# A change to a kernel

A Trainium2 kernel in Tile for eight cores. Each change is traced through the code before it is run; then its result is given, and at the end why.

## The inputs

From the reference program:

~~~python
D_MODEL = 1024
BATCH = 1
SEQ = 1024
DEPTH = 1
CHUNK = 64
Q_BLOCK = 128
ATT_WIDTH = D_MODEL // 2
N_DIFF_HEADS = 4
DIFF_HEAD_DIM = ATT_WIDTH // (2 * N_DIFF_HEADS)
GMLP_WIDTH = D_MODEL - ATT_WIDTH
N_GMLP_GROUPS = 4
GMLP_GROUP_DIM = GMLP_WIDTH // N_GMLP_GROUPS
GMLP_CHUNK = 128
IN_WIDTH = 3 * ATT_WIDTH + 2 * GMLP_WIDTH
D_FF = 2816
CONV_WIDTH = 3
ROPE_THETA = 10000.0
LN_EPS = 1e-5
DEEPNORM_ALPHA = (2 * DEPTH) ** 0.25
DEEPNORM_BETA = (8 * DEPTH) ** -0.25
kernel_name = "hybrid_diffattn_gmlp_convffn_deepnorm"
_first_inputs = setup_float32
_narrow_inputs = setup_float32
~~~

The reference program's inputs, by name, type and shape, before any split over the cores:

~~~text
x: bfloat16 [1, 1024, 1024]
w_in: bfloat16 [1, 1024, 2560]
lambda_q1: bfloat16 [1, 64]
lambda_k1: bfloat16 [1, 64]
lambda_q2: bfloat16 [1, 64]
lambda_k2: bfloat16 [1, 64]
subln_g: bfloat16 [1, 128]
gmlp_ln_g: bfloat16 [1, 512]
gmlp_ln_b: bfloat16 [1, 512]
w_spatial: bfloat16 [1, 4, 128, 128]
b_spatial: bfloat16 [1, 4, 128]
w_out: bfloat16 [1, 1024, 1024]
ln1_g: bfloat16 [1, 1024]
ln1_b: bfloat16 [1, 1024]
w_gate: bfloat16 [1, 1024, 2816]
w_up: bfloat16 [1, 1024, 2816]
conv_w: bfloat16 [1, 3, 2816]
conv_b: bfloat16 [1, 2816]
w_down: bfloat16 [1, 2816, 1024]
ln2_g: bfloat16 [1, 1024]
ln2_b: bfloat16 [1, 1024]
~~~

## The kernel

This version passes the check below.

~~~python
import math
import numpy as np
import ml_dtypes
import concourse.bass as bass
from concourse import mybir
from concourse.replica_groups import get_cc_xor_peer_info
F32 = mybir.dt.float32
BF = mybir.dt.bfloat16
ACT = mybir.ActivationFunctionType
ALU = mybir.AluOpType
AX = mybir.AxisListType
ALPHA = 2.0 ** 0.25
LAMBDA_INIT = 0.8 - 0.6 * math.exp(-0.3 * 0)
EPS = 1e-5
ALL8 = ("core_a", "core_b", "hbm")
GROUPS = [list(range(8))]
NEG = -1e30
def input_shard_spec():
    return {
        "x": (None, ALL8, None),
        "w_gate": (None, None, ALL8),
        "w_up": (None, None, ALL8),
        "conv_w": (None, None, ALL8),
        "conv_b": (None, ALL8),
    }
def _bf(a):
    return np.ascontiguousarray(np.asarray(a, dtype=np.float32).astype(ml_dtypes.bfloat16))
def _tables():
    pos = np.arange(1024, dtype=np.float64)
    inv = 1.0 / (10000.0 ** (np.arange(0, 64, 2, dtype=np.float64) / 64))
    ang = pos[None, :] * inv[:, None]
    cos = np.cos(ang)
    sin = np.sin(ang)
    trig = np.stack([cos, sin], axis=1)
    ident = np.eye(128)
    rot = np.zeros((64, 64))
    for j in range(32):
        rot[j + 32, j] = -1.0
        rot[j, j + 32] = 1.0
    sc = np.ones((1, 128))
    sc[0, :64] = 0.125
    big_r = np.zeros((128, 128))
    big_r[:64, :64] = rot
    big_r[64:, 64:] = rot
    tri = np.triu(np.ones((128, 128)))
    mats = np.stack([ident * sc, big_r * sc, tri], axis=1)
    hi = _bf(ALPHA * ident)
    lo = _bf(ALPHA * ident - hi.astype(np.float64))
    return _bf(trig), _bf(ident), _bf(mats), np.ascontiguousarray(np.stack([hi, lo], axis=1))
def kernel(tc, ins, outs):
    nc = tc.nc
    out = outs[0]
    trig_np, id_np, mats_np, al_np = _tables()
    al_d = nc.inline_tensor(al_np, name="al_const")
    trig_d = nc.inline_tensor(trig_np, name="trig_const")
    id_d = nc.inline_tensor(id_np, name="id_const")
    mats_d = nc.inline_tensor(mats_np, name="mats_const")
    E = mybir.EngineType
    x = ins["x"][0]
    w_in = ins["w_in"][0]
    pid = nc.sync.partition_id()
    head = pid // 2
    def after(later, earlier, sync=True):
        tc.add_manual_dep(later.ins, earlier.ins.name, mybir.DependencyInfo(
            mybir.DependencyClass.Sync if sync else mybir.DependencyClass.NoSync, mybir.DependencyReason.DATA), reason="order")
    with tc.sbuf_pool(name="sb", bufs=1) as pool, tc.sbuf_pool(name="wk", bufs=2) as work, \
            tc.psum_pool(name="pa", bufs=2) as pa, tc.psum_pool(name="pb", bufs=4) as pb, \
            tc.manual_schedule(engines={E.PE, E.Activation, E.DVE, E.SP, E.Pool}):
        def bank(name, dt=F32, shape=None):
            return pb.tile(shape or [128, 512], dt, name=name, tag="B")
        def wide(name):
            return pa.tile([128, 1024], F32, name=name, tag="A")
        NP, KP = 4, 2
        ident = pool.tile([128, 128], BF, name="ident")
        nc.scalar.dma_start(out=ident[:], in_=id_d[:, :])
        mats = pool.tile([128, 3, 128], BF, name="mats")
        nc.scalar.dma_start(out=mats[:], in_=mats_d[:, :, :])
        nc.scalar.preload_act_table_set("natural_log_exp_and_others")
        x_own = pool.tile([128, 1024], BF, name="x_own")
        nc.sync.dma_start(out=x_own[:], in_=x[:, :])
        w_qk = pool.tile([128, 8, 128], BF, name="w_qk")
        w_v = pool.tile([128, 8, 128], BF, name="w_v")
        trig = pool.tile([128, 2, 1024], BF, name="trig")
        nc.sync.dma_start(out=w_qk[:, :, 0:64], in_=w_in[:, bass.ds(pid * 64, 64)].rearrange("(k p) c -> p k c", p=128))
        nc.sync.dma_start(out=w_qk[:, :, 64:128], in_=w_in[:, bass.ds(pid * 64 + 512, 64)].rearrange("(k p) c -> p k c", p=128))
        nc.sync.dma_start(out=trig[0:32], in_=trig_d[:, :, :])
        vec = pool.tile([29, 128], BF, name="vec")
        nc.vector.memset(vec[:], 0.0)
        CB = 16
        nc.sync.dma_start(out=vec[0:8, :], in_=ins["ln1_g"][0].rearrange("(k p) -> k p", p=128))
        nc.sync.dma_start(out=vec[8:16, :], in_=ins["ln1_b"][0].rearrange("(k p) -> k p", p=128))
        for ft, n in ((0, 128), (1, 128), (2, 96)):
            nc.sync.dma_start(out=vec[CB + 3 * ft:CB + 3 + 3 * ft, 0:n], in_=ins["conv_w"][0, :, ft * 128:ft * 128 + n])
        nc.sync.dma_start(out=vec[CB + 9:CB + 11, :], in_=ins["conv_b"][0, 0:256].rearrange("(t f) -> t f", f=128))
        nc.sync.dma_start(out=vec[CB + 11:CB + 12, 0:96], in_=ins["conv_b"][0:1, 256:352])
        nc.sync.dma_start(out=vec[28:29, :], in_=ins["subln_g"][0:1, :])
        w_zb = [pool.tile([128, 8, 512], BF, name=f"w_zb{h}", tag=f"w_zb{h}") for h in range(2)]
        al_id = pool.tile([128, 2, 128], BF, name="al_id")
        w_sp = pool.tile([128, 4, 128], BF, name="w_sp")
        bs_row = pool.tile([1, 512], BF, name="bs_row")
        lg_bc = pool.tile([128, 512], BF, name="lg_bc")
        lb_bc = pool.tile([128, 512], BF, name="lb_bc")
        gated = []
        def load_zb(h):
            return nc.sync.dma_start(out=w_zb[h][:],
                                     in_=w_in[:, 1536 + h * 512:2048 + h * 512].rearrange("(k p) c -> p k c", p=128))
        gated.append(nc.sync.dma_start(out=w_v[:], in_=w_in[:, bass.ds(head * 128 + 1024, 128)].rearrange("(k p) c -> p k c", p=128)))
        load_zb(1)
        nc.sync.dma_start(out=w_sp[:], in_=ins["w_spatial"][0].rearrange("g t s -> t g s"))
        nc.sync.dma_start(out=bs_row[:], in_=ins["b_spatial"].rearrange("o g t -> o (g t)"))
        load_zb(0)
        nc.sync.dma_start(out=al_id[:], in_=al_d[:, :, :])
        nc.sync.dma_start(out=lg_bc[:], in_=ins["gmlp_ln_g"][0:1, :].broadcast_to([128, 512]))
        nc.sync.dma_start(out=lb_bc[:], in_=ins["gmlp_ln_b"][0:1, :].broadcast_to([128, 512]))
        w_o = pool.tile([128, 8, 1024], BF, name="w_o")
        for h in (1, 0):
            nc.sync.dma_start(out=w_o[:, 4 * h:4 * h + 4, :],
                              in_=ins["w_out"][0, 512 * h:512 * h + 512, :].rearrange("(k p) c -> p k c", p=128))
        w_g = pool.tile([128, 8, 352], BF, name="w_g")
        w_u = pool.tile([128, 8, 352], BF, name="w_u")
        zero = pool.tile([128, 512], BF, name="zero")
        nc.vector.memset(zero[:], 0.0)
        neghalf = pool.tile([128, 4], F32, name="neghalf")
        nc.vector.memset(neghalf[:], -0.5)
        negm = pool.tile([128, 8, 128], BF, name="negm")
        nc.vector.memset(negm[:], 0.0)
        v_aug = pool.tile([128, 8, 129], BF, name="v_aug")
        nc.vector.memset(v_aug[:, :, 128:129], 1.0)
        eps = pool.tile([128, 1], F32, name="eps")
        nc.vector.memset(eps[:], EPS)
        ones = pool.tile([128, 128], BF, name="ones")
        nc.vector.memset(ones[:], 1.0)
        qk_aug = pool.tile([128, 2, 1024], BF, name="qk_aug")
        qv = qk_aug[96:97, 0, :].rearrange("p (b c) -> p b c", c=128)
        kv = qk_aug[96:97, 1, :].rearrange("p (b c) -> p b c", c=128)
        o_send = pool.tile([128, 8, 128], BF, name="o_send")
        o_recv = pool.tile([128, 8, 128], BF, name="o_recv")
        x1T_send = pool.tile([128, 8, 128], BF, name="x1T_send")
        KORD = (0, 1, 4, 5, 2, 3, 6, 7)
        h_send = [pool.tile([128, 1024], BF, name=f"h_send{i}") for i in range(3)]
        h_recv = [pool.tile([128, 8, 128], BF, name=f"h_recv{i}") for i in range(3)]
        y_send = pool.tile([128, 1024], BF, name="y_send")
        xT = pool.tile([128, NP, 8, KP, 128], BF, name="xT", tag="xT")
        lamv = pool.tile([128, 4, 64], BF, name="lamv")
        xoT = pool.tile([128, 8, 128], BF, name="xoT")
        pT = pool.tile([128, 8, 1024], BF, name="pT", tag="pT")
        with tc.collective(replica_groups=GROUPS, sems=NP + 1, shared_outs=[xT[:], o_recv[:]]) as cc:
            def warm(n):
                wm = wide("warm")
                for i in range(n):
                    nc.tensor.matmul(wm[:, 0:512], zero[:, 0:128], zero[:], start=True, stop=True)
            warm(4)
            for i in range(NP):
                tp = bank("tp", BF, [128, KP, 128])
                for n in range(KP):
                    k = i * KP + n
                    nc.tensor.transpose(tp[:, n, :], x_own[:, k * 128:k * 128 + 128], ident[:])
                dst = xoT[:, i * KP:i * KP + KP, :]
                if i % 2 == 0:
                    nc.vector.tensor_copy(dst, tp[:])
                else:
                    nc.scalar.copy(dst, tp[:])
                inc = cc.remote_dma_broadcast_einops(xT[:, i], dst, remote_sem=cc.sems[i], repeat="R p k f -> S p R k f")
                cc.wait_inc(cc.sems[i], inc, acquire=[xT[:, i]])
            warm(11)
            nc.vector.tensor_copy(trig[32:64], trig[0:32])
            nc.vector.tensor_copy(trig[64:128], trig[0:64])
            nc.gpsimd.memset(qk_aug[64:97, :, :], 0.0)
            nc.gpsimd.memset(qk_aug[64:65, 1, :], 1.0)
            nc.gpsimd.memset(qv[:, :, 0:64], NEG)
            nc.gpsimd.memset(kv[:, :, 64:128], 1.0)
            for i, n in enumerate(["lambda_q1", "lambda_k1", "lambda_q2", "lambda_k2"]):
                nc.gpsimd.dma_start(out=lamv[:, i, :], in_=ins[n][0:1, :].broadcast_to([128, 64]))
            nc.gpsimd.memset(h_send[2][96:128, :], 0.0)
            def turn(h, qk_ps):
                cs = slice(h * 512, h * 512 + 512)
                qk_sb = work.tile([128, 512], BF, name="qk_sb")
                nc.scalar.copy(qk_sb[:], qk_ps[:])
                qa = work.tile([128, 512], BF, name="qa")
                qb = work.tile([128, 512], BF, name="qb")
                nc.vector.tensor_tensor(qa[:], qk_sb[:], trig[:, 0, cs], ALU.mult)
                nc.vector.tensor_tensor(qb[:], qk_sb[:], trig[:, 1, cs], ALU.mult)
                return qa, qb
            def turn_mm(ab):
                rp = bank("rp")
                for n in range(2):
                    nc.tensor.matmul(rp[:], mats[:, n, :], ab[n][:], start=(n == 0), stop=(n == 1))
                return rp
            v_todo = [(rb, k) for rb in range(8) for k in range(8)]
            v_ps = []
            def v_proj(count):
                for _ in range(min(count, len(v_todo))):
                    rb, k = v_todo.pop(0)
                    if rb % 4 == 0 and k == 0:
                        v_ps.append(bank("v_ps"))
                    o = rb % 4 * 128
                    nc.tensor.matmul(v_ps[-1][:, o:o + 128], xT[:, k // KP, rb, k % KP, :], w_v[:, k, :],
                                     start=(k == 0), stop=(k == 7))
            def v_copy(h):
                nc.scalar.copy(v_aug[:, 4 * h:4 * h + 4, 0:128], v_ps[h][:].rearrange("p (b c) -> p b c", b=4))
            def scores(i, s_ps, o):
                qs = slice(i * 128, i * 128 + 128)
                for c0 in range(0, i * 128, 512):
                    c1 = min(c0 + 512, i * 128)
                    nc.tensor.matmul(s_ps[:, o + c0:o + c1], qk_aug[0:65, 0, qs], qk_aug[0:65, 1, c0:c1], start=True, stop=True)
                nc.tensor.matmul(s_ps[:, o + i * 128:o + i * 128 + 128], qk_aug[0:97, 0, qs], qk_aug[0:97, 1, qs], start=True, stop=True)
            def row_max(i, s_ps, o):
                nc.vector.tensor_reduce(negm[:, i, 64:65], s_ps[:, o:o + i * 128 + 128], AX.X, ALU.max, negate=True)
            def put_max(i0, i1):
                m_ps = bank("m_ps")
                for i in range(i0, i1):
                    nc.tensor.matmul(m_ps[:, (i - i0) * 128:(i - i0) * 128 + 128], negm[:, i, :], ident[:], start=True, stop=True)
                nc.scalar.copy(qk_aug[64:65, 0, i0 * 128:i1 * 128], m_ps[64:65, 0:(i1 - i0) * 128])
            def s_mm(js, i0, i1):
                st = bank("st_ps")
                o = 0
                for j in js:
                    ks = slice(j * 128, j * 128 + 128)
                    q0 = max(j, i0) * 128
                    if j >= i0:
                        nc.tensor.matmul(st[:, o:o + 128], qk_aug[0:97, 1, ks], qk_aug[0:97, 0, ks], start=True, stop=True)
                        o += 128
                        q0 += 128
                    w = i1 * 128 - q0
                    if w:
                        nc.tensor.matmul(st[:, o:o + w], qk_aug[0:65, 1, ks], qk_aug[0:65, 0, q0:i1 * 128], start=True, stop=True)
                        o += w
                return st
            def s_exp(js, i0, i1, st):
                if js[-1] <= i0 and len(js) > 1:
                    w = (i1 - i0) * 128
                    nc.scalar.activation(pT[:, js[0]:js[-1] + 1, i0 * 128:i1 * 128],
                                         st[:, 0:len(js) * w].rearrange("p (j q) -> p j q", q=w), ACT.Exp)
                    return
                o = 0
                for j in js:
                    q0 = max(j, i0) * 128
                    w = i1 * 128 - q0
                    nc.scalar.activation(pT[:, j, q0:i1 * 128], st[:, o:o + w], ACT.Exp)
                    o += w
            def probs(js, i0, i1):
                s_exp(js, i0, i1, s_mm(js, i0, i1))
            rec = pool.tile([128, 8], F32, name="rec")
            def attend_mm(o_ps, i, js):
                for j in js:
                    nc.tensor.matmul(o_ps[:, i % 2, 0:129], pT[:, j, i * 128:i * 128 + 128], v_aug[:, j, :],
                                     start=(j == 0), stop=(j == i))
            def attend(i0):
                o_ps = (o_w[:, i0 * 128:i0 * 128 + 512] if i0 % 4 == 0 else bank("o_b")[:]).rearrange("p (n c) -> p n c", n=2)
                for i in (i0, i0 + 1):
                    attend_mm(o_ps, i, range(i + 1))
                attend_out(o_ps, i0)
            def attend_out(o_ps, i0):
                nc.vector.reciprocal(rec[:, i0:i0 + 2], o_ps[:, :, 128])
                nc.vector.tensor_tensor(o_send[:, i0:i0 + 2, :], o_ps[:, :, 0:128],
                                        rec[:, i0:i0 + 2].unsqueeze(2).broadcast_to([128, 2, 128]), ALU.mult)
            lp = pool.tile([128, 2, 64], F32, name="lp")
            ls = pool.tile([128, 2], F32, name="ls")
            le = pool.tile([128, 2], F32, name="le")
            nlam = pool.tile([128, 1], F32, name="nlam")
            qk_ps = [bank("qk0"), bank("qk1")]
            for p in range(NP):
                for h in range(2):
                    for n in range(KP):
                        k = p * KP + n
                        m = nc.tensor.matmul(qk_ps[h][:], w_qk[:, k, :], xT[:, p, 4 * h:4 * h + 4, n, :], start=(k == 0), stop=(k == 7))
                        if p == 0 and h == 0 and n == 0:
                            after(gated[0], m)
                if p < NP - 1:
                    warm(2)
            ab = [turn(0, qk_ps[0]), turn(1, qk_ps[1])]
            warm(2)
            v_proj(5)
            rp = [turn_mm(ab[0])]
            v_proj(4)
            rp.append(turn_mm(ab[1]))
            for t in range(2):
                nc.scalar.copy(qk_aug[0:64, t, 0:512], rp[0][64 * t:64 * t + 64, :])
            nc.vector.tensor_copy(qk_aug[0:64, 0, 512:1024], rp[1][0:64, :])
            nc.scalar.copy(qk_aug[0:64, 1, 512:1024], rp[1][64:128, :])
            v_proj(8)
            s01, s3, s2 = wide("s01"), wide("s3"), bank("s2")
            scores(0, s01, 0)
            scores(1, s01, 512)
            scores(3, s3, 0)
            scores(2, s2, 0)
            row_max(0, s01, 0)
            row_max(1, s01, 512)
            row_max(3, s3, 0)
            row_max(2, s2, 0)
            def score_max(i):
                sw = wide("s_w")
                scores(i, sw, 0)
                row_max(i, sw, 0)
            v_proj(8)
            score_max(4)
            v_proj(4)
            put_max(0, 4)
            score_max(5)
            v_proj(3)
            st = [s_mm([0], 0, 4), s_mm([1, 3], 0, 4)]
            s_exp([0], 0, 4, st[0])
            s_exp([1, 3], 0, 4, st[1])
            score_max(6)
            probs([2], 0, 4)
            v_proj(8)
            put_max(4, 6)
            score_max(7)
            probs([0, 1], 4, 6)
            probs([2, 3], 4, 6)
            nc.vector.tensor_tensor(lp[:], lamv[:, 0::2, :], lamv[:, 1::2, :], ALU.mult)
            nc.vector.tensor_reduce(ls[:], lp[:], AX.X, ALU.add)
            v_proj(14)
            put_max(6, 8)
            probs([4, 5], 4, 6)
            v_copy(0)
            probs([0, 1], 6, 8)
            v_proj(64)
            o_w = wide("o_w")
            attend(0)
            probs([2, 3], 6, 8)
            attend(2)
            v_copy(1)
            probs([4, 5], 6, 8)
            probs([6, 7], 6, 8)
            nc.scalar.activation(le[:], ls[:], ACT.Exp)
            attend(4)
            nc.vector.tensor_tensor(nlam[:], le[:, 1:2], le[:, 0:1], ALU.subtract)
            nc.vector.tensor_scalar(nlam[:], nlam[:], -LAMBDA_INIT, None, ALU.add)
            o_x = wide("o_x")[:].rearrange("p (n c) -> p n c", n=2)
            wsT = pool.tile([128, 4, 128], BF, name="wsT")
            tpw = bank("tpw", BF, [128, 4, 128])
            for g in range(4):
                nc.tensor.transpose(tpw[:, g, :], w_sp[:, g, :], ident[:])
            vec_ps = bank("vec_ps", BF, [128, 64])
            nc.tensor.transpose(vec_ps[:, 0:29], vec[:], ident[0:29, 0:29])
            attend_mm(o_x, 6, range(4))
            attend_mm(o_x, 7, range(4))
            attend_mm(o_x, 6, range(4, 7))
            attend_mm(o_x, 7, range(4, 8))
            attend_out(o_x, 6)
            nc.vector.tensor_tensor(wsT[:], tpw[:], mats[:, 2, :].unsqueeze(1).broadcast_to([128, 4, 128]), ALU.mult)
            cols = pool.tile([128, 29], F32, name="cols")
            nc.vector.tensor_copy(cols[:], vec_ps[:, 0:29])
            sub_g = pool.tile([128, 1], F32, name="sub_g")
            nc.vector.tensor_scalar(sub_g[:], cols[:, 28:29], 1.0 - LAMBDA_INIT, None, ALU.mult)
            zg = wide("zg")
            zu = wide("zu")
            def g_mm(k0, k1):
                for k in range(k0, k1):
                    nc.tensor.matmul(zg[:, 0:512], xoT[:, k, :], w_zb[1][:, k, :], start=(k == 0), stop=(k == 7))
            def u_mm(g):
                for k in range(8):
                    nc.tensor.matmul(zu[:, g * 128:g * 128 + 128], w_zb[0][:, k, g * 128:g * 128 + 128], xoT[:, k, :],
                                     start=(k == 0), stop=(k == 7))
            inc = cc.remote_dma_broadcast_einops(o_recv[:], o_send[:], remote_sem=cc.sems[NP], rearrange="R p S f -> S p R f")
            o_trig = cc.last_trigger
            cc.wait_inc(cc.sems[NP], inc, acquire=[o_recv[:]])
            g_mm(0, 8)
            nc.scalar.preload_act_table_set("gelu_and_others")
            for g in range(4):
                u_mm(g)
            vg = pool.tile([128, 512], F32, name="vg")
            nc.scalar.activation(vg[:], zg[:, 0:512], ACT.Gelu)
            uT = pool.tile([128, 512], BF, name="uT")
            nc.scalar.activation(uT[:], zu[:, 0:512], ACT.Gelu)
            nc.scalar.preload_act_table_set("natural_log_exp_and_others")
        d = nc.sync.dma_start(out=w_g[:], in_=ins["w_gate"][0].rearrange("(k p) c -> p k c", p=128))
        after(d, o_trig)
        nc.sync.dma_start(out=w_u[:], in_=ins["w_up"][0].rearrange("(k p) c -> p k c", p=128))
        bc = {}
        for n in ("ln1_g", "ln1_b", "ln2_g", "ln2_b"):
            bc[n] = pool.tile([128, 1024], BF, name=n + "_bc")
            nc.sync.dma_start(out=bc[n][:], in_=ins[n][0:1, :].broadcast_to([128, 1024]))
        x1T = pool.tile([128, NP, 8, KP, 128], BF, name="x1T", tag="xT")
        w_d2 = pool.tile([96, 8, 1024], BF, name="w_d2", tag="pT")
        w_d = pool.tile([128, 8, 2, 1024], BF, name="w_d")
        wd_src = ins["w_down"][0].rearrange("(r f) d -> r f d", r=8)
        with tc.collective(replica_groups=GROUPS, sems=NP + 3, shared_outs=[x1T[:], *[t[:] for t in h_recv]]) as cc:
            sems = list(cc.sems)
            catT = pool.tile([128, 8, 128], BF, name="catT")
            sg6 = pool.tile([128, 4, 6], F32, name="sg6")
            mv = pool.tile([128, 4, 2], F32, name="mv")
            rs = pool.tile([128, 4], F32, name="rs")
            for g in range(4):
                nc.vector.bn_stats(sg6[:, g, :], vg[:, g * 128:g * 128 + 128])
            for g in range(4):
                nc.vector.bn_aggr(mv[:, g, :], sg6[:, g, :])
            nc.gpsimd.tensor_scalar(rs[:], mv[:, :, 1], EPS, None, ALU.add)
            nc.gpsimd.tensor_tensor(rs[:], rs[:], neghalf[:], ALU.pow)
            mixs = [bank("mix0"), bank("mix1")]
            for h in range(2):
                for n in range(2):
                    nc.tensor.matmul(mixs[h][:], al_id[:, n, :], x_own[:, h * 512:h * 512 + 512], start=(n == 0), stop=False)
            def mix_mm(h, k, last=False):
                nc.tensor.matmul(mixs[h][:], catT[:, k, :], w_o[:, k, h * 512:h * 512 + 512], start=False, stop=last)
            vn = pool.tile([128, 4, 128], BF, name="vn")
            od = pool.tile([128, 4, 128], F32, name="od")
            sq = pool.tile([128, 4, 128], BF, name="sq")
            ss = pool.tile([128, 4], F32, name="ss")
            for e in range(2):
                nc.vector.scalar_tensor_tensor(od[:, 2 * e:2 * e + 2, :], o_recv[:, 4 * e + 1:4 * e + 4:2, :], nlam[:],
                                               o_recv[:, 4 * e:4 * e + 3:2, :], ALU.mult, ALU.add)
            for g in range(4):
                nc.vector.scalar_tensor_tensor(sq[:, g, :], od[:, g, :], 1.0, od[:, g, :], ALU.mult, ALU.mult, accum_out=ss[:, g:g + 1])
            nc.scalar.activation(ss[:], ss[:], ACT.Ln, bias=eps[:], scale=1.0 / 128)
            nc.scalar.activation(ss[:], ss[:], ACT.Exp, scale=-0.5)
            for g in range(4):
                nc.vector.tensor_scalar(vn[:, g, :], vg[:, g * 128:g * 128 + 128], mv[:, g, 0:1], rs[:, g:g + 1],
                                        ALU.subtract, ALU.mult)
            odn = pool.tile([128, 4, 128], BF, name="odn")
            for g in range(4):
                if g % 2 == 0:
                    nc.vector.tensor_scalar(odn[:, g, :], od[:, g, :], ss[:, g:g + 1], None, ALU.mult)
                else:
                    nc.scalar.activation(odn[:, g, :], od[:, g, :], ACT.Copy, scale=ss[:, g:g + 1])
            warm(7)
            tpa = [bank("tpa0", BF, [128, 2, 128]), bank("tpa1", BF, [128, 2, 128])]
            for g in (0, 2, 1, 3):
                nc.tensor.transpose(tpa[g // 2][:, g % 2, :], odn[:, g, :], ident[:])
            nc.scalar.activation(catT[:, 0:2, :], tpa[0][:], ACT.Copy, scale=sub_g[:])
            nc.scalar.activation(catT[:, 2:4, :], tpa[1][:], ACT.Copy, scale=sub_g[:])
            vnf = vn[:].rearrange("p g d -> p (g d)")
            nc.vector.tensor_tensor(vnf, vnf, lg_bc[:], ALU.mult)
            nc.vector.tensor_tensor(vnf, vnf, lb_bc[:], ALU.add)
            for k in range(4):
                mix_mm(0, k)
            gate = bank("gate")
            for g in range(4):
                gs = slice(g * 128, g * 128 + 128)
                nc.tensor.matmul(gate[:, gs], vn[:, g, :], wsT[:, g, :], start=True, stop=False)
                nc.tensor.matmul(gate[:, gs], ones[0:1, :], bs_row[:, gs], start=False, stop=True)
            for k in range(4):
                mix_mm(1, k)
            warm(2)
            nc.vector.tensor_tensor(catT[:, 4:8, :].rearrange("p g t -> p (g t)"), gate[:], uT[:], ALU.mult)
            for h in range(2):
                for k in range(4, 8):
                    mix_mm(h, k, k == 7)
            warm(6)
            def stats(acc, name):
                s6 = pool.tile([128, 2, 6], F32, name=name + "_s6")
                m2 = pool.tile([128, 2], F32, name=name + "_m2")
                for h in range(2):
                    nc.vector.bn_stats(s6[:, h, :], acc[h][:])
                nc.vector.bn_aggr(m2[:], s6[:])
                rst = pool.tile([128, 1], F32, name=name + "_rst")
                nc.scalar.activation(rst[:], m2[:, 1:2], ACT.Ln, bias=eps[:])
                nc.scalar.activation(rst[:], rst[:], ACT.Exp, scale=-0.5)
                return m2, rst
            m1, rst1 = stats(mixs, "l1")
            nb = pool.tile([128, 1], F32, name="nb")
            nc.vector.scalar_tensor_tensor(nb[:], m1[:, 0:1], -1.0, rst1[:], ALU.mult, ALU.mult)
            xn = pool.tile([128, 1024], BF, name="xn")
            for e in range(2):
                es = slice(e * 256, e * 256 + 256)
                fs = slice(512 + e * 256, 768 + e * 256)
                nc.vector.tensor_scalar(xn[:, es], mixs[0][:, es], m1[:, 0:1], rst1[:], ALU.subtract, ALU.mult)
                nc.scalar.activation(xn[:, fs], mixs[1][:, es], ACT.Identity, bias=nb[:], scale=rst1[:])
            tpx = []
            for i in range(NP):
                tpx.append(bank("tpx", BF, [128, KP, 128]))
                for n in range(KP):
                    k = KORD[i * KP + n]
                    nc.tensor.transpose(tpx[i][:, n, :], xn[:, k * 128:k * 128 + 128], ident[:])
            warm(8)
            for i in range(NP):
                for n in range(KP):
                    q = i * KP + n
                    k = KORD[q]
                    if i % 2 == 0:
                        nc.vector.tensor_scalar(x1T_send[:, q, :], tpx[i][:, n, :], cols[:, k:k + 1], cols[:, 8 + k:9 + k], ALU.mult, ALU.add)
                    else:
                        nc.scalar.activation(x1T_send[:, q, :], tpx[i][:, n, :], ACT.Identity, bias=cols[:, 8 + k:9 + k], scale=cols[:, k:k + 1])
            nc.scalar.preload_act_table_set("silu_and_others")
            for i in range(NP):
                inc = cc.remote_dma_broadcast_einops(x1T[:, i], x1T_send[:, i * KP:i * KP + KP, :], remote_sem=sems[i],
                                                     repeat="R p k f -> S p R k f")
                cc.wait_inc(sems[i], inc, acquire=[x1T[:, i]])
            x_trig = cc.last_trigger
            for r in range(8):
                d = nc.sync.dma_start(out=w_d[:, r, :, :], in_=wd_src[r, 0:256, :].rearrange("(t p) d -> p t d", p=128))
                if r == 0:
                    after(d, x_trig)
            nc.sync.dma_start(out=w_d2[:], in_=wd_src[:, 256:352, :].rearrange("r p d -> p r d"))
            t1 = pool.tile([128, 1024], F32, name="t1", tag="t1")
            ax1 = pool.tile([128, 1024], BF, name="ax1")
            nc.vector.tensor_tensor(t1[:], xn[:], bc["ln1_g"][:], ALU.mult)
            nc.vector.tensor_tensor(t1[:], t1[:], bc["ln1_b"][:], ALU.add)
            nc.vector.tensor_scalar(ax1[:], t1[:], ALPHA, None, ALU.mult)
            y_all = [pool.tile([128, 8, 512], BF, name=f"y_all{h}", tag=f"w_zb{h}") for h in range(2)]
            for h in range(2):
                nc.gpsimd.memset(y_all[h][:], 0.0)
            def rhs_of(q, h):
                return x1T[:, q // KP, 4 * h:4 * h + 4, q % KP, :]
            for ft, n in ((0, 128), (1, 128), (2, 96)):
                fs = slice(ft * 128, ft * 128 + n)
                gp = wide("gp")
                ups = [bank("up0"), bank("up1")]
                def mm(w, dst, q, h):
                    nc.tensor.matmul(dst, w[:, KORD[q], fs], rhs_of(q, h), start=(q == 0), stop=(q == 7))
                if ft == 0:
                    for p in range(NP):
                        for h in range(2):
                            for q in range(p * KP, p * KP + KP):
                                mm(w_g, gp[0:n, h * 512:h * 512 + 512], q, h)
                        for h in range(2):
                            for q in range(p * KP, p * KP + KP):
                                mm(w_u, ups[h][0:n, :], q, h)
                else:
                    for h in range(2):
                        for q in range(8):
                            mm(w_g, gp[0:n, h * 512:h * 512 + 512], q, h)
                    for h in range(2):
                        for q in range(8):
                            mm(w_u, ups[h][0:n, :], q, h)
                cb = CB + 3 * ft
                yc = work.tile([128, 1024], F32, name="yc")
                nc.scalar.activation(yc[0:n, :], gp[0:n, :], ACT.Identity, bias=cols[0:n, CB + 9 + ft:CB + 10 + ft], scale=cols[0:n, cb + 2:cb + 3])
                nc.vector.scalar_tensor_tensor(yc[0:n, 1:1024], gp[0:n, 0:1023], cols[0:n, cb + 1:cb + 2], yc[0:n, 1:1024], ALU.mult, ALU.add)
                nc.vector.scalar_tensor_tensor(yc[0:n, 2:1024], gp[0:n, 0:1022], cols[0:n, cb:cb + 1], yc[0:n, 2:1024], ALU.mult, ALU.add)
                sg = work.tile([128, 1024], BF, name="sg")
                nc.scalar.activation(sg[0:n, :], yc[0:n, :], ACT.Silu)
                for h in range(2):
                    hs = slice(h * 512, h * 512 + 512)
                    nc.vector.tensor_tensor(h_send[ft][0:n, hs], ups[h][0:n, :], sg[0:n, hs], ALU.mult)
                inc = cc.remote_dma_broadcast_einops(h_recv[ft][:], h_send[ft][:].rearrange("p (s f) -> p s f", s=8),
                                                     remote_sem=sems[NP + ft], rearrange="R p S f -> S p R f")
                cc.wait_inc(sems[NP + ft], inc, acquire=[h_recv[ft][:]])
            nc.scalar.preload_act_table_set("natural_log_exp_and_others")
            dn = [bank("dn0"), bank("dn1")]
            for h in range(2):
                nc.tensor.matmul(dn[h][:], ident[:], ax1[:, h * 512:h * 512 + 512], start=True, stop=False)
            for ft, n in ((0, 128), (1, 128), (2, 96)):
                for h in range(2):
                    hs = slice(h * 512, h * 512 + 512)
                    for r in range(8):
                        wsl = w_d[:, r, ft, hs] if ft < 2 else w_d2[:, r, hs]
                        nc.tensor.matmul(dn[h][:], h_recv[ft][0:n, r, :], wsl, start=False, stop=(ft == 2 and r == 7))
            m2, rst2 = stats(dn, "l2")
            nb2 = pool.tile([128, 1], F32, name="nb2")
            yn = pool.tile([128, 512], F32, name="yn", tag="t1")
            yb = pool.tile([128, 512], BF, name="yb")
            nc.vector.scalar_tensor_tensor(yn[:], dn[0][:], m2[:, 0:1], bc["ln2_g"][:, 0:512], ALU.subtract, ALU.mult)
            nc.vector.scalar_tensor_tensor(nb2[:], m2[:, 0:1], -1.0, rst2[:], ALU.mult, ALU.mult)
            nc.scalar.activation(yb[:], dn[1][:], ACT.Identity, bias=nb2[:], scale=rst2[:])
            nc.vector.scalar_tensor_tensor(y_send[:, 0:512], yn[:], rst2[:], bc["ln2_b"][:, 0:512], ALU.mult, ALU.add)
            nc.vector.tensor_tensor(yb[:], yb[:], bc["ln2_g"][:, 512:1024], ALU.mult)
            nc.vector.tensor_tensor(y_send[:, 512:1024], yb[:], bc["ln2_b"][:, 512:1024], ALU.add)
        with tc.collective(replica_groups=GROUPS, sems=2, shared_outs=[y_all[0][:], y_all[1][:]]) as cc:
            for arm in tc.SwitchCoreId([E.Pool], n=128):
                rank = arm.logical % 8
                to = get_cc_xor_peer_info(arm.logical, rank)
                for h in range(2):
                    cc.remote_dma(y_all[h][:, rank, :], y_send[:, h * 512:h * 512 + 512], remote_sem=cc.sems[h],
                                  pid=to.peer_pid, routing_id=to.peer_routing_id, dma_engine_mask=to.peer_dma_mask)
                if rank == 0:
                    got = sum(bin(get_cc_xor_peer_info(arm.logical + r, r).peer_dma_mask).count("1") for r in range(8))
                    for h in range(2):
                        cc.wait_inc(cc.sems[h], got, acquire=[y_all[h][:]])
            for h in range(2):
                nc.sync.dma_start(out=out[0, :, h * 512:h * 512 + 512].rearrange("(r p) d -> p r d", p=128), in_=y_all[h][:])
~~~

## The check

Each version is built for the chip and then run in the instruction-level simulator with its race detector on. The run must end, and the outputs must be finite and agree with the reference within bounds. A version can fail by a data race, a semaphore race, a deadlock, NaN or inf, wrong values, a read of memory that it has not written, or a refusal by the build. The simulator fills memory that was never written with NaN and refuses most reads of bytes that still belong to an earlier tile. Tile gives a tile its slot at its first write; tiles of one tag take their slots in the order in which the code first writes them, while other ready work may be reordered; a deadlock over slots is found when the kernel is built.

## Change 1, to the kernel above

~~~diff
--- before.py
+++ after.py
@@ -84,6 +84,7 @@
         nc.sync.dma_start(out=w_qk[:, :, 0:64], in_=w_in[:, bass.ds(pid * 64, 64)].rearrange("(k p) c -> p k c", p=128))
         nc.sync.dma_start(out=w_qk[:, :, 64:128], in_=w_in[:, bass.ds(pid * 64 + 512, 64)].rearrange("(k p) c -> p k c", p=128))
         nc.sync.dma_start(out=trig[0:32], in_=trig_d[:, :, :])
+        nc.sync.dma_start(out=w_v[:], in_=w_in[:, bass.ds(head * 128 + 1024, 128)].rearrange("(k p) c -> p k c", p=128))
         vec = pool.tile([29, 128], BF, name="vec")
         nc.vector.memset(vec[:], 0.0)
         CB = 16
@@ -104,8 +105,7 @@
         def load_zb(h):
             return nc.sync.dma_start(out=w_zb[h][:],
                                      in_=w_in[:, 1536 + h * 512:2048 + h * 512].rearrange("(k p) c -> p k c", p=128))
-        gated.append(nc.sync.dma_start(out=w_v[:], in_=w_in[:, bass.ds(head * 128 + 1024, 128)].rearrange("(k p) c -> p k c", p=128)))
-        load_zb(1)
+        gated.append(load_zb(1))
         nc.sync.dma_start(out=w_sp[:], in_=ins["w_spatial"][0].rearrange("g t s -> t g s"))
         nc.sync.dma_start(out=bs_row[:], in_=ins["b_spatial"].rearrange("o g t -> o (g t)"))
         load_zb(0)
@@ -186,16 +186,13 @@
                 for n in range(2):
                     nc.tensor.matmul(rp[:], mats[:, n, :], ab[n][:], start=(n == 0), stop=(n == 1))
                 return rp
-            v_todo = [(rb, k) for rb in range(8) for k in range(8)]
-            v_ps = []
+            v_todo = [(p, rb, n) for p in range(NP) for rb in range(8) for n in range(KP)]
             def v_proj(count):
                 for _ in range(min(count, len(v_todo))):
-                    rb, k = v_todo.pop(0)
-                    if rb % 4 == 0 and k == 0:
-                        v_ps.append(bank("v_ps"))
+                    p, rb, n = v_todo.pop(0)
                     o = rb % 4 * 128
-                    nc.tensor.matmul(v_ps[-1][:, o:o + 128], xT[:, k // KP, rb, k % KP, :], w_v[:, k, :],
-                                     start=(k == 0), stop=(k == 7))
+                    nc.tensor.matmul(v_ps[rb // 4][:, o:o + 128], xT[:, p, rb, n, :], w_v[:, p * KP + n, :],
+                                     start=False, stop=(p == NP - 1 and n == KP - 1 and rb % 4 == 3))
             def v_copy(h):
                 nc.scalar.copy(v_aug[:, 4 * h:4 * h + 4, 0:128], v_ps[h][:].rearrange("p (b c) -> p b c", b=4))
             def scores(i, s_ps, o):
@@ -259,6 +256,9 @@
             le = pool.tile([128, 2], F32, name="le")
             nlam = pool.tile([128, 1], F32, name="nlam")
             qk_ps = [bank("qk0"), bank("qk1")]
+            v_ps = [bank("v0"), bank("v1")]
+            for h in range(2):
+                nc.tensor.matmul(v_ps[h][:], zero[:, 0:128], zero[:], start=True, stop=False)
             for p in range(NP):
                 for h in range(2):
                     for n in range(KP):
@@ -267,10 +267,9 @@
                         if p == 0 and h == 0 and n == 0:
                             after(gated[0], m)
                 if p < NP - 1:
-                    warm(2)
+                    v_proj(7)
             ab = [turn(0, qk_ps[0]), turn(1, qk_ps[1])]
-            warm(2)
-            v_proj(5)
+            v_proj(13)
             rp = [turn_mm(ab[0])]
             v_proj(4)
             rp.append(turn_mm(ab[1]))
@@ -292,63 +291,52 @@
                 sw = wide("s_w")
                 scores(i, sw, 0)
                 row_max(i, sw, 0)
-            v_proj(8)
+            v_proj(4)
             score_max(4)
             v_proj(4)
             put_max(0, 4)
             score_max(5)
-            v_proj(3)
+            v_proj(4)
             st = [s_mm([0], 0, 4), s_mm([1, 3], 0, 4)]
             s_exp([0], 0, 4, st[0])
             s_exp([1, 3], 0, 4, st[1])
             score_max(6)
             probs([2], 0, 4)
-            v_proj(8)
+            v_proj(64)
             put_max(4, 6)
             score_max(7)
+            v_copy(0)
+            v_copy(1)
             probs([0, 1], 4, 6)
             probs([2, 3], 4, 6)
             nc.vector.tensor_tensor(lp[:], lamv[:, 0::2, :], lamv[:, 1::2, :], ALU.mult)
             nc.vector.tensor_reduce(ls[:], lp[:], AX.X, ALU.add)
-            v_proj(14)
+            zg = bank("zg")
+            def g_mm(k0, k1):
+                for k in range(k0, k1):
+                    nc.tensor.matmul(zg[:], xoT[:, k, :], w_zb[1][:, k, :], start=(k == 0), stop=(k == 7))
+            g_mm(0, 3)
             put_max(6, 8)
             probs([4, 5], 4, 6)
-            v_copy(0)
-            probs([0, 1], 6, 8)
-            v_proj(64)
             o_w = wide("o_w")
             attend(0)
+            probs([0, 1], 6, 8)
             probs([2, 3], 6, 8)
             attend(2)
-            v_copy(1)
             probs([4, 5], 6, 8)
+            g_mm(3, 5)
             probs([6, 7], 6, 8)
             nc.scalar.activation(le[:], ls[:], ACT.Exp)
             attend(4)
             nc.vector.tensor_tensor(nlam[:], le[:, 1:2], le[:, 0:1], ALU.subtract)
             nc.vector.tensor_scalar(nlam[:], nlam[:], -LAMBDA_INIT, None, ALU.add)
             o_x = wide("o_x")[:].rearrange("p (n c) -> p n c", n=2)
-            wsT = pool.tile([128, 4, 128], BF, name="wsT")
-            tpw = bank("tpw", BF, [128, 4, 128])
-            for g in range(4):
-                nc.tensor.transpose(tpw[:, g, :], w_sp[:, g, :], ident[:])
-            vec_ps = bank("vec_ps", BF, [128, 64])
-            nc.tensor.transpose(vec_ps[:, 0:29], vec[:], ident[0:29, 0:29])
             attend_mm(o_x, 6, range(4))
             attend_mm(o_x, 7, range(4))
             attend_mm(o_x, 6, range(4, 7))
             attend_mm(o_x, 7, range(4, 8))
             attend_out(o_x, 6)
-            nc.vector.tensor_tensor(wsT[:], tpw[:], mats[:, 2, :].unsqueeze(1).broadcast_to([128, 4, 128]), ALU.mult)
-            cols = pool.tile([128, 29], F32, name="cols")
-            nc.vector.tensor_copy(cols[:], vec_ps[:, 0:29])
-            sub_g = pool.tile([128, 1], F32, name="sub_g")
-            nc.vector.tensor_scalar(sub_g[:], cols[:, 28:29], 1.0 - LAMBDA_INIT, None, ALU.mult)
-            zg = wide("zg")
             zu = wide("zu")
-            def g_mm(k0, k1):
-                for k in range(k0, k1):
-                    nc.tensor.matmul(zg[:, 0:512], xoT[:, k, :], w_zb[1][:, k, :], start=(k == 0), stop=(k == 7))
             def u_mm(g):
                 for k in range(8):
                     nc.tensor.matmul(zu[:, g * 128:g * 128 + 128], w_zb[0][:, k, g * 128:g * 128 + 128], xoT[:, k, :],
@@ -356,12 +344,23 @@
             inc = cc.remote_dma_broadcast_einops(o_recv[:], o_send[:], remote_sem=cc.sems[NP], rearrange="R p S f -> S p R f")
             o_trig = cc.last_trigger
             cc.wait_inc(cc.sems[NP], inc, acquire=[o_recv[:]])
-            g_mm(0, 8)
+            g_mm(5, 8)
+            wsT = pool.tile([128, 4, 128], BF, name="wsT")
+            tpw = bank("tpw", BF, [128, 4, 128])
+            for g in range(4):
+                nc.tensor.transpose(tpw[:, g, :], w_sp[:, g, :], ident[:])
+            vec_ps = bank("vec_ps", BF, [128, 64])
+            nc.tensor.transpose(vec_ps[:, 0:29], vec[:], ident[0:29, 0:29])
+            nc.vector.tensor_tensor(wsT[:], tpw[:], mats[:, 2, :].unsqueeze(1).broadcast_to([128, 4, 128]), ALU.mult)
+            cols = pool.tile([128, 29], F32, name="cols")
+            nc.vector.tensor_copy(cols[:], vec_ps[:, 0:29])
+            sub_g = pool.tile([128, 1], F32, name="sub_g")
+            nc.vector.tensor_scalar(sub_g[:], cols[:, 28:29], 1.0 - LAMBDA_INIT, None, ALU.mult)
             nc.scalar.preload_act_table_set("gelu_and_others")
             for g in range(4):
                 u_mm(g)
             vg = pool.tile([128, 512], F32, name="vg")
-            nc.scalar.activation(vg[:], zg[:, 0:512], ACT.Gelu)
+            nc.scalar.activation(vg[:], zg[:], ACT.Gelu)
             uT = pool.tile([128, 512], BF, name="uT")
             nc.scalar.activation(uT[:], zu[:, 0:512], ACT.Gelu)
             nc.scalar.preload_act_table_set("natural_log_exp_and_others")
@@ -394,6 +393,8 @@
                     nc.tensor.matmul(mixs[h][:], al_id[:, n, :], x_own[:, h * 512:h * 512 + 512], start=(n == 0), stop=False)
             def mix_mm(h, k, last=False):
                 nc.tensor.matmul(mixs[h][:], catT[:, k, :], w_o[:, k, h * 512:h * 512 + 512], start=False, stop=last)
+            gate = wide("gate")[:, 0:512]
+            nc.tensor.matmul(gate, ones[0:1, :], bs_row[:], start=True, stop=False)
             vn = pool.tile([128, 4, 128], BF, name="vn")
             od = pool.tile([128, 4, 128], F32, name="od")
             sq = pool.tile([128, 4, 128], BF, name="sq")
@@ -423,17 +424,13 @@
             vnf = vn[:].rearrange("p g d -> p (g d)")
             nc.vector.tensor_tensor(vnf, vnf, lg_bc[:], ALU.mult)
             nc.vector.tensor_tensor(vnf, vnf, lb_bc[:], ALU.add)
+            for g in range(4):
+                nc.tensor.matmul(gate[:, g * 128:g * 128 + 128], vn[:, g, :], wsT[:, g, :], start=False, stop=(g == 3))
             for k in range(4):
                 mix_mm(0, k)
-            gate = bank("gate")
-            for g in range(4):
-                gs = slice(g * 128, g * 128 + 128)
-                nc.tensor.matmul(gate[:, gs], vn[:, g, :], wsT[:, g, :], start=True, stop=False)
-                nc.tensor.matmul(gate[:, gs], ones[0:1, :], bs_row[:, gs], start=False, stop=True)
             for k in range(4):
                 mix_mm(1, k)
-            warm(2)
-            nc.vector.tensor_tensor(catT[:, 4:8, :].rearrange("p g t -> p (g t)"), gate[:], uT[:], ALU.mult)
+            nc.vector.tensor_tensor(catT[:, 4:8, :].rearrange("p g t -> p (g t)"), gate, uT[:], ALU.mult)
             for h in range(2):
                 for k in range(4, 8):
                     mix_mm(h, k, k == 7)
~~~

### Trace

1. Hunks in order.
- The `w_v` load moves up on the sync queue, before the `vec` loads.
- `gated` now holds `load_zb(1)`, the write of `w_zb[1]`.
- `v_proj` walks `(p, rb, n)` and accumulates with `start=False`.
- `v_ps` becomes two tag-B banks `v0`, `v1`, opened by a zero matmul.
- `warm(2)` gives way to `v_proj(7)` and `v_proj(13)`; later counts shift.
- `v_copy` moves up. `zg` moves from tag A to tag B, and `g_mm` splits into 0-3, 3-5, 5-8. `attend(0)` precedes `probs([0, 1], 6, 8)`.
- `wsT`, `tpw`, `vec_ps`, `cols`, `sub_g` move after the send of `o_send`.
- `gate` moves from tag B to tag A, opened by one bias matmul over 512 columns; `warm(2)` before its use goes.

2. Loads. Does anything read `w_v` before it lands? The tile is created before the moved line, its shape [128, 8, 128] and source slice are unchanged, and `head` is set at the top. The first reader is `v_proj(7)` after p = 0, a tracked read. `after(gated[0], m)` now makes `load_zb(1)` wait for the first q/k matmul `m`. Can `m` wait for something behind that DMA on the sync queue? `m` reads `w_qk` and `xT[:, 0]`. `w_qk` is loaded ahead of it. `xT` comes from `x_own`, also loaded ahead, with `ident` from the scalar queue. What stands behind begins with `w_sp`, `bs_row`, `w_zb[0]`, `al_id`, `lg_bc`, `lb_bc`, `w_o`; none feeds `m`. No cycle.

3. Names. `v_proj` and `v_copy` close over `v_ps`, which is assigned in `kernel` before the first call, `v_proj(7)`. Inside `v_proj`, `p, rb, n = v_todo.pop(0)` binds locals, so the outer loop's `p` and `n` keep their values.

4. Counts and `xT` availability. 4 * 8 * 2 = 64 items, 16 per p. After p = 0: items 0-6. After p = 1: 7-13. After p = 2: 14-20, so p is at most 1. `v_proj(13)`: 21-33, reaching p = 2. Then 4 gives 38, 8 gives 46, 4, 4, 4 give 58, and `v_proj(64)` takes the last 6. All 64 are issued before both `v_copy` calls, and every `xT[:, p]` read has its wait by then.

5. Values in `v0`, `v1`. Does an interleaved accumulation lose partial sums? The opener, `zero[:, 0:128]` by `zero[:]`, has start=True over 128 partitions and 512 columns: it writes 0 and sets all bits of the bank. No later matmul there has start. Under the Trainium skill's PSUM page, a matmul without `first_mm` adds where the bit is set, so four column groups in one bank add safely. Item (0, 0, 0) adds xT[:,0,0,0] with w_v[:,0] into columns 0-127; a middle one, (2, 5, 1), adds k = 5 into columns 128-255 of `v1`; the last, (3, 7, 1), adds k = 7 into 384-511 of `v1`. Each output block gets k = 0..7 once, with k = p * KP + n matching the layout in which `xT` was sent.

6. Stop flags. Only rb = 3 and rb = 7 carry stop=True, each the last write to its bank. The PSUM page gives `last_mm` no effect of its own; what a simulator check might ask of the other columns is not in the printed lines. Both copies to `v_aug` read after the bank's last matmul by dependency.

7. Tag-B slots, 4 in all. First writes run v0, v1, qk0, qk1, once the four `tp` tiles are released by copies issued earlier. Then rp0 needs a slot while v0 and v1 stay open until much later. If slots rotated strictly, rp0 would wait for v0, whose later matmuls stand behind rp0 on TensorE: a deadlock. Is rotation strict? In the passing code the sequence is qk0, qk1, v_ps, rp, rp, s2, m_ps; the seventh would want v_ps's slot after 29 of its 32 matmuls. Strict rotation would hang there too, while slots drawn as they free do not. So rp0 and rp1 take the slots of qk0 and qk1, released by the `qk_sb` copies.

8. Two slots now serve everything until `v_copy`. s2 needs rp0, read by two ACT copies issued before. m_ps(0,4) needs rp1, read by a DVE and an ACT copy issued before. `st[0]` needs s2's `row_max`, issued before; `st[1]` needs m_ps's ACT copy, issued before. Both exps follow both `s_mm`, but both tiles fit in two slots. `probs([2])` takes st[0]'s, put_max(4,6) the other. Then `v_copy` frees v0 and v1; ACT reaches them after the m_ps(4,6) copy, whose input PE issues after `v_proj(64)`. From there zg holds one, leaving three for st, m_ps and o_b, each read soon after its write. No cycle.

9. Attention order. `attend(0)` reads `pT` rows 0-1 for queries 0-255 and `v_aug` blocks 0-1; both exps and copies are earlier in the ACT stream. `attend(2)` reads rows 0-3, `attend(4)` rows 0-5 at 512-767, written by probs([0,1]), ([2,3]), ([4,5]) for 4-6. Closed.

10. `zg`. Start at k = 0 and stop at k = 7 survive the splits (0-3, 3-5, 5-8). Matmuls in between go to other banks. `zg[:]` is [128, 512] fp32, one bank. Gelu reads it before `vg` feeds `bn_stats`.

11. Tag A. Sequence: s_w, o_w, o_x, zu, gate, wm. zu follows o_w's `attend_out` of `attend(4)`; gate follows `attend_out(o_x, 6)`; `warm(7)` follows zu's Gelu. All are issued earlier. `warm(6)` can use wm's freed slot. Tag B then holds mix0, mix1, tpa0, tpa1, after tpw, vec_ps and zg are read.

12. `gate`. The bias matmul has K = 1: `ones[0:1, :]` by `bs_row[:]`, output [128, 512] in the first bank of a two-bank tile. It sets every bit; four start=False matmuls add vn by wsT at their columns, giving the old sum. They need `vn` after the `lg_bc` and `lb_bc` steps, and DVE needs nothing from the `mix_mm` behind them. DVE's product reads after all four.

13. Moved `tpw` and `vec_ps`: `cols`, `sub_g`, `wsT` are written before their readers in the second collective. The last `xT` read now comes earlier than `x1T` needs.

14. Weighing. No fault was met. The riskiest access is the long-lived start=False accumulation in `v0`/`v1`, closed by the full-bank matmul with `start=True, stop=False`; slot pressure on tag B is next, closed by step 8. What remains is a check on stop flags over a partial bank. A pass is expected.

Verdict before the run: it passes the check (chance of passing: 88 in 100).

### Result

The version passed the check.

## Why change 1 passed

A near version deadlocked:

~~~text
concourse.bass_interp.DeadlockException: Deadlock detected!
Tile tpa1_625 (needed by I-627, InstMatmult from kernel.py::421) is waiting for a slot of tag 'B' of pool 'pb' (bufs=4); all of that tag's slots are held by gate_593, mix0_587, mix1_588, tpa0_624.
If the tiles on a line above must be live at the same time, raise bufs= for their tag or give some of them another tag.
Core 0, ins I-628, InstMatmult from kernel.py::421 deadlocked waiting for instruction I-627, InstMatmult from kernel.py::421 to start in instruction I-628
Core 0, ins I-629, InstMatmult from kernel.py::421 deadlocked waiting for instruction I-628, InstMatmult from kernel.py::421 to start in instruction I-629
[cut]
~~~

From that version to this one:

~~~diff
--- before.py
+++ after.py
@@ -394,6 +394,6 @@
             def mix_mm(h, k, last=False):
                 nc.tensor.matmul(mixs[h][:], catT[:, k, :], w_o[:, k, h * 512:h * 512 + 512], start=False, stop=last)
-            gate = bank("gate")
-            nc.tensor.matmul(gate[:], ones[0:1, :], bs_row[:], start=True, stop=False)
+            gate = wide("gate")[:, 0:512]
+            nc.tensor.matmul(gate, ones[0:1, :], bs_row[:], start=True, stop=False)
             vn = pool.tile([128, 4, 128], BF, name="vn")
             od = pool.tile([128, 4, 128], F32, name="od")
@@ -431,5 +431,5 @@
             for k in range(4):
                 mix_mm(1, k)
-            nc.vector.tensor_tensor(catT[:, 4:8, :].rearrange("p g t -> p (g t)"), gate[:], uT[:], ALU.mult)
+            nc.vector.tensor_tensor(catT[:, 4:8, :].rearrange("p g t -> p (g t)"), gate, uT[:], ALU.mult)
             for h in range(2):
                 for k in range(4, 8):
~~~

The change writes `gate` for the first time before the `tpa` transposes, as `nc.tensor.matmul(gate, ones[0:1, :], bs_row[:], start=True, stop=False)`, and keeps it live until the product into `catT[:, 4:8, :]`. Tag B has `bufs=4`. Across that stretch `mix0` and `mix1` are open accumulations, and `for g in (0, 2, 1, 3)` writes tpa0, tpa1, tpa0, tpa1. So tpa0 cannot be finished or read before tpa1 has its slot, and both must be live together: two mixes and two `tpa` tiles fill the tag.

`gate = wide("gate")[:, 0:512]` keeps it right by taking the slot from tag A. There `gate` and the `wm` of `warm(7)` fit in two slots, since `attend_out(o_x, 6)` and the Gelu of `zu` have freed the earlier tiles.

The near version had `bank("gate")`. Its message names `gate_593, mix0_587, mix1_588, tpa0_624` as the holders, with tpa1 refused at I-627. The matmuls and product that would free `gate` come later in the code, and I-628 waits for I-627. The slot rule is the message's; the order is the code's.

In the passing kernel `bank("gate")` stood after the transposes and the `catT` copies that release `tpa`, so it was safe on tag B.

The trace in hindsight. The deciding one is step 11: `gate` is on tag A, and "Tag B then holds mix0, mix1, tpa0, tpa1", which recounts to exactly four of four slots. The trace did not say that the order (0, 2, 1, 3) needs both `tpa` tiles at once, nor that a fifth tile would deadlock. Step 14 instead ranks `v0`/`v1` first and rests tag-B pressure on step 8, so the tight place is only partly named.

Recounted: 64 items, 58 before the last call, and 29 of 32 in step 7 hold. Step 7 inferred slot handling from the passing code. Step 6 left open a check on stop flags over part of a bank; the run raised none. A chip run is not run.

To carry over. When an accumulation is opened earlier than before, recount the live tiles of its tag up to its last read, including tiles whose writes interleave on an engine that `tc.manual_schedule` orders and so must be live together.
